# A change to a kernel

A Trainium2 kernel in Tile. Each change is traced through the code before it is run; then its result is given, and at the end why.

## The inputs

From the reference program:

~~~python
D_MODEL = 1024
BATCH = 1
SEQ = 512
DEPTH = 4
CTX_LEN = 256
GRID_W = 64
N_MIXERS = 3
N_CONV_LAYERS = (DEPTH + 2) // N_MIXERS
N_RWKV_LAYERS = (DEPTH + 1) // N_MIXERS
N_ATTN_LAYERS = DEPTH // N_MIXERS
CONV_WIDTH = 31
RWKV_HEAD = 64
RWKV_HEADS = D_MODEL // RWKV_HEAD
DECAY_LORA = 64
ICLR_LORA = 64
ATTN_HEAD = 128
ATTN_Q_HEADS = D_MODEL // 64
ATTN_KV_HEADS = ATTN_Q_HEADS // 2
ATTN_GROUP = ATTN_Q_HEADS // ATTN_KV_HEADS
ATTN_QW = ATTN_Q_HEADS * ATTN_HEAD
ATTN_KVW = ATTN_KV_HEADS * ATTN_HEAD
Q_BLOCK = 128
ROPE_THETA = 10000.0
AXIS_DIM = ATTN_HEAD // 2
NORM_EPS = 1e-6
LN_EPS = 1e-5
GN_EPS = 64e-5
kernel_name = "hybrid_conv_rwkv7_gqa_prefix_dit"
~~~

The reference program's inputs, by name, type and shape:

~~~text
x: float32 [1, 512, 1024]
c: float32 [1, 1024]
ctx: float32 [1, 256, 1024]
c_ctx: float32 [1024]
norm_g: float32 [4, 1024]
mod_w: float32 [4, 1024, 3072]
mod_b: float32 [4, 3072]
conv_w_in: float32 [2, 1024, 3072]
conv_dw: float32 [2, 31, 1024]
conv_db: float32 [2, 1024]
conv_ln_g: float32 [2, 1024]
conv_ln_b: float32 [2, 1024]
conv_w_out: float32 [2, 1024, 1024]
rwkv_mu: float32 [1, 6, 1024]
rwkv_w_r: float32 [1, 1024, 1024]
rwkv_w_k: float32 [1, 1024, 1024]
rwkv_w_v: float32 [1, 1024, 1024]
rwkv_w_g: float32 [1, 1024, 1024]
rwkv_w0: float32 [1, 2, 1024]
rwkv_w1: float32 [1, 2, 1024, 64]
rwkv_w2: float32 [1, 2, 64, 1024]
rwkv_a0: float32 [1, 2, 1024]
rwkv_a1: float32 [1, 2, 1024, 64]
rwkv_a2: float32 [1, 2, 64, 1024]
rwkv_k_k: float32 [1, 1024]
rwkv_k_a: float32 [1, 1024]
rwkv_r_k: float32 [1, 16, 64]
rwkv_ln_g: float32 [1, 1024]
rwkv_ln_b: float32 [1, 1024]
rwkv_w_o: float32 [1, 1024, 1024]
attn_w_in: float32 [1, 1024, 6144]
attn_q_g: float32 [1, 128]
attn_k_g: float32 [1, 128]
attn_w_out: float32 [1, 2048, 1024]
final_g: float32 [1024]
~~~

## The kernel

This version passes the check below. Parts that the changes do not touch are left out, as marked.

~~~python
from contextlib import ExitStack
import numpy as np
import concourse.bass as bass
import concourse.tile as tile
from concourse import mybir
F32 = mybir.dt.float32
F32R = mybir.dt.float32r
AF = mybir.ActivationFunctionType
ALU = mybir.AluOpType
AX = mybir.AxisListType
PSUM = bass.MemoryType.PSUM
DRAM = bass.MemoryType.DRAM
D = 1024
P = 128
NT = D // P
CTX = 256
SEQ = 512
TOK = CTX + SEQ
# ... lines 19 to 42 left out
class Trunk:
# ... lines 44 to 53 left out
    def vector_groups(self):
# ... lines 55 to 80 left out
        self.VT = self.cp.tile([P, r], F32, name="VT")
# ... lines 82 to 93 left out
            ps = self.ps_s.tile([P, 512], F32, tag="sm", name="vps")
# ... lines 95 to 108 left out
    def mm3(self, segs, w, x, kt, m0=0, m=P, k0=0, first=True, last=True):
        nc = self.nc
        (wh, wl), (xh, xl) = w, x
        for k in range(kt):
            for i, (a, b) in enumerate(((wh, xh), (wh, xl), (wl, xh))):
                for ps, ts in segs:
                    nc.tensor.matmul(ps, a[:, k, m0:m0 + m], b[k0 + k][:, ts],
                                     start=first and k == 0 and i == 0,
                                     stop=last and k == kt - 1 and i == 2)
    def modulation(self, i, w=512):
        nc = self.nc
        modT = self.modT[i]
        b = self.vbase[f"mod_b{i}"]
# ... lines 122 to 128 stand in the diff
                                  .rearrange("(k p) c -> p k c", p=P))
                for k in range(4):
                    nc.tensor.matmul(ps[32 * k:32 * k + 32, :w], self.sc[:, h * 4 + k, :], raw[:, k, :],
                                     start=h == 0, stop=h == 1)
# ... lines 133 to 139 stand in the diff
            nc.vector.tensor_tensor(out=modT[:, t, :], in0=pt[:, 0:2 * nq].rearrange("p (q t) -> p q t", t=2),
                                    in1=self.VT[:, b + t.start:b + t.stop].unsqueeze(2).to_broadcast([P, nq, 2]), op=ALU.add)
            if 2 * half <= n < 4 * half:
                h = slice(t.start - NT, t.stop - NT)
# ... lines 144 to 152 left out
        self.stat_ps = self.ps_b.tile([P, 1024], F32, tag="big", name="stat")
        self.stat_segs = [(0, CTX, SEQ)] if lat_only else [(0, CTX, SEQ), (512, 0, CTX)]
    def stat_add(self, m):
        nc = self.nc
        sq = self.scratch("sq")
        for o, t0, n in self.stat_segs:
# ... lines 159 to 161 left out
    def stat_end(self):
        nc = self.nc
        self.rpool = ExitStack()
        rp = self.rpool.enter_context(self.tc.tile_pool(name="rp", bufs=1, side="right"))
        self.R = R = rp.tile([P, TOK], F32, tag="R", name="R", bufs=1)
        for o, t0, n in self.stat_segs:
# ... lines 168 to 184 left out
    def conv_layer(self, i, j, lat_only, filler):
# ... lines 186 to 200 left out
        with tc.tile_pool(name="cv", bufs=1) as cv, tc.tile_pool(name="cd", bufs=1, space=DRAM) as cd:
# ... lines 202 to 207 left out
                ps = self.ps_b.tile([P, 1024], F32, tag="big", name="cps")
# ... lines 209 to 211 left out
            for m in range(NT):
                pb = project(1, m)
                pa = project(0, m)
# ... lines 215 to 237 left out
            for m in range(NT):
                pg = project(2, m)
                sg = cv.tile([P, TOK], F32, tag="sg", name="sg", bufs=2)
# ... lines 241 to 245 left out
            pm = self.ps_b.tile([P, 1024], F32, tag="big", name="pm")
            pq = self.ps_b.tile([P, 1024], F32, tag="big", name="pq")
            for m in range(NT):
                sq = self.tp.tile([P, 783], F32, tag="sq", name="sqy")
# ... lines 250 to 265 left out
            for m in range(NT):
                z = cv.tile([P, max(width, TOK)], F32, tag="yp", name="z", bufs=3)[:, :TOK]
                sg = cv.tile([P, TOK], F32, tag="sg", name="sg2", bufs=2)
# ... lines 269 to 280 left out
    def out_proj(self, i, w_out, y, segs):
# ... lines 282 to 284 left out
        for m in range(NT):
            w = self.wload(w_out[:, m * P:(m + 1) * P], NT, P, nc.gpsimd)
            ps = self.ps_b.tile([P, 1024], F32, tag="big", name="ops")
            self.mm3([(ps[:, 512 * s:512 * s + n], slice(t0, t0 + n)) for s, t0, n in segs], w, y, NT)
# ... lines 289 to 293 left out
                self.stat_add(m)
        if i < DEPTH - 1:
            self.stat_end()
# ... lines 297 to 303 stand in the diff
        self.dx = keep("dx")
        for m in range(NT):
            nc.sync.dma_start(self.dx[m][:, :CTX], self.xc[m])
            nc.sync.dma_start(self.dx[m][:, CTX:], self.xl[m])
        with tc.tile_pool(name="rk", bufs=1) as rk:
            self.T = [rk.tile([P, TOK], F32, name=f"T{d}", tag=f"T{d}") for d in range(2)]
            for d in range(2):
                z = slice(64, 128) if d == 0 else slice(0, 64)
# ... lines 312 to 316 left out
            for sl, h in ((0, slice(0, 64)), (1, slice(64, 128))):
# ... lines 318 to 320 left out
                nc.vector.tensor_scalar(out=self.MS[h, o + 1, :], in0=ka[h], scalar1=0.5, scalar2=None, op0=ALU.mult)
            self.KB = rk.tile([P, 2, NT], F32, name="KB")
            nc.vector.tensor_scalar(out=self.KB[:, 0, :], in0=ka, scalar1=-1.0, scalar2=2.0, op0=ALU.mult, op1=ALU.add)
# ... lines 324 to 334 stand in the diff
            nc.sync.dma_start(self.xc[m], self.dx[m][:, :CTX])
            nc.sync.dma_start(self.xl[m], self.dx[m][:, CTX:])
        with ExitStack() as c3:
            self.open_pools(c3)
            hp = c3.enter_context(tc.tile_pool(name="yp", bufs=1))
# ... lines 340 to 342 left out
            for k in range(NT):
                t = self.tp.tile([P, TOK + 1], F32, tag="gt", name="gt")
# ... lines 345 to 355 left out
            for m in range(NT):
                w = self.wload(I["rwkv_w_g"][0][:, m * P:(m + 1) * P], NT, P, nc.gpsimd)
                pg = self.ps_b.tile([P, 1024], F32, tag="big", name="pg")
# ... lines 359 to 363 left out
                bv = self.tp.tile([P, TOK], F32, tag="yb", name="yb")
                nc.sync.dma_start(bv, self.dbv[m])
                for o, t0, n in ((0, 0, CTX), (512, CTX, SEQ)):
                    pr = self.ps_s.tile([P, 512], F32, tag="sm", name="pr")
# ... lines 368 to 371 left out
                nc.gpsimd.tensor_tensor(out=y, in0=y, in1=bv, op=ALU.add)
                nc.vector.tensor_tensor(out=y, in0=y, in1=g, op=ALU.mult)
                nc.scalar.activation(yh[:, m, :], y, AF.Copy)
# ... lines 375 to 385 stand in the diff
        def norm(m):
            for z in (0, CTX + 1, W - 1):
                nc.gpsimd.memset(H[m][:, z:z + 1], 0.0)
            for s, o, t0, n in segs:
                hs = H[m][:, 1 + o:1 + o + n]
                nc.vector.scalar_tensor_tensor(out=hs, in0=self.xs(m, s), scalar=self.gs[i][:, m, s:s + 1],
                                               in1=self.R[:, t0:t0 + n], op0=ALU.mult, op1=ALU.mult)
                nc.scalar.activation(hs, hs, AF.Identity, bias=self.shift_c(i, m, s))
            t = self.tp.tile([P, 783], F32, tag="sq", name="nb")
            nc.gpsimd.tensor_tensor(out=t[:, :W - 2], in0=H[m][:, 0:W - 2], in1=H[m][:, 2:W], op=ALU.add)
            nc.vector.scalar_tensor_tensor(out=XX[m], in0=t[:, :W - 2], scalar=0.5, in1=H[m][:, 1:W - 1],
# ... lines 397 to 403 stand in the diff
                                           in1=H[k][:, 1:W - 1], op0=ALU.mult, op1=ALU.add)
        def plain(n, k, tag="mt"):
            t = self.tp.tile([P, 783], F32, tag=tag, name=tag, bufs=1 if tag == "mt" else 2)[:, :W - 2]
# ... lines 407 to 422 left out
        mk, mv, mr = (Mix(n) for n in (2, 3, 0))
# ... lines 424 to 429 left out
        fp = c1.enter_context(tc.tile_pool(name="f1", bufs=1))
        self.mark("L1lora")
        def project(w, x):
            ps = self.ps_b.tile([P, 1024], F32, tag="big", name="pps")
            self.mm3([(ps[:, 0:CTX], slice(0, CTX)), (ps[:, 512:1024], slice(CTX + 1, CTX + 1 + SEQ))], w, x, NT)
            return ps
        psegs = [(0, 0, CTX), (512, CTX, SEQ)]
        def evac(dst, ps, f):
            for o, t0, n in psegs:
                f(dst[:, t0:t0 + n], ps[:, o:o + n], t0, n)
        def lora(n, name, done):
# ... lines 441 to 447 stand in the diff
                    nc.tensor.matmul(ps[:, o:o + n_], wr[:, k, :], t[:, t0:t0 + n_], start=k == 0, stop=k == NT - 1)
                if k == NT - 1:
                    done(ps)
                if k % 2:
                    yield
        def wcol(name, m):
            return self.wload(I[name][0][:, m * P:(m + 1) * P], NT, P, nc.vector)
        def phase(label, name, x, nxt, body, post, ahead):
            self.mark(label)
            for m in range(NT):
                w = ahead.pop(0)
                if m + 2 < NT:
                    ahead.append(wcol(name, m + 2))
                ps = project(w, (x.h, x.l))
                st = body(m, ps)
                for f in fillers[:1]:
                    if next(f, f) is f:
                        fillers.pop(0)
                if nxt is not None:
                    nxt.step()
                if m:
                    post(m - 1, prev)
                prev = st
            return lambda: post(NT - 1, prev)
        HA, HB = slice(0, 64), slice(64, 128)
        AL = fp.tile([P, TOK], F32, name="AL")
        def decay_done(ps):
# ... lines 475 to 477 left out
        def rate_done(ps):
            evac(AL, ps, lambda d, p, t0, n: nc.scalar.activation(d, p, AF.Copy))
        def gate_lerp():
            for k in range(NT):
                nc.sync.dma_start(self.dgx[k], plain(5, k))
                yield
        fillers = [lora(1, "rwkv_w1", decay_done), lora(4, "rwkv_a1", rate_done),
                   mod3, gate_lerp()]
        ahead = [wcol("rwkv_w_k", 0), wcol("rwkv_w_k", 1)]
        A2 = fp.tile([P, D], F32, name="A2")
        nc.sync.dma_start(A2, I["rwkv_a2"][0].rearrange("d l c -> (d l) c"))
        def k_body(m, ps):
            k = self.tp.tile([P, TOK], F32, tag="t", name="k")
            evac(k, ps, lambda d, p, t0, n: nc.scalar.activation(d, p, AF.Copy))
            for n, h in ((1, HA), (0, HB)):
                nc.sync.dma_start(self.dF[m][h, n, :], k[h])
            kp = fp.tile([P, TOK], F32, tag="f0", name="kp", bufs=2)
            nc.gpsimd.tensor_scalar(out=kp, in0=k, scalar1=self.vec("k_k")[:, m:m + 1], scalar2=0.0, op0=ALU.mult, op1=ALU.add)
            sq = self.tp.tile([P, TOK], F32, tag="sq", name="ksq")
            nc.scalar.activation(sq, kp, AF.Square)
# ... lines 498 to 504 stand in the diff
                nc.scalar.activation(rn[:, t0:t0 + n], pn[:, o:o + n], AF.Sqrt, bias=self.eps_k)
            nc.vector.reciprocal(rn, rn)
# ... lines 507 to 531 stand in the diff
                    nc.tensor.matmul(pa[:, o:o + n], A2[w, m * P:(m + 1) * P], AL[w, t0:t0 + n], start=True, stop=True)
                    nc.scalar.activation(t[:, t0:t0 + n], pa[:, o:o + n], AF.Tanh, scale=0.5,
                                         bias=self.a0h[:, d * NT + m:d * NT + m + 1])
                nc.sync.dma_start(self.dF[m][:, 4 + d, :], t)
                ta.append(t)
            k = self.tp.tile([P, TOK], F32, tag="mt2", name="kl", bufs=1)
            for n, h in ((1, HA), (0, HB)):
                nc.sync.dma_start(k[h], self.dF[m][h, n, :])
            q = self.tp.tile([P, TOK], F32, tag="sq", name="q")
            nc.vector.scalar_tensor_tensor(out=q, in0=k, scalar=self.vec("r_k")[:, m:m + 1], in1=r, op0=ALU.mult, op1=ALU.mult)
            u = fp.tile([P, TOK], F32, tag="f2", name="u")
            nc.gpsimd.tensor_tensor(out=u, in0=ta[0], in1=ta[1], op=ALU.add)
            nc.vector.tensor_scalar(out=u, in0=u, scalar1=self.KB[:, 1, m:m + 1], scalar2=self.KB[:, 0, m:m + 1],
                                    op0=ALU.mult, op1=ALU.add)
# ... lines 546 to 603 stand in the diff
            Rw = RW[2 * d + p % 2]
            if h == 0:
                z = 64 if d == 0 else 0
                cc = slice(p * P, (p + 1) * P)
# ... lines 608 to 614 stand in the diff
            pz = sm("pz")
            for j in range(3):
# ... lines 617 to 623 stand in the diff
            yield
            pc = sm("pc")
# ... lines 626 to 636 stand in the diff
                yield
                share.tensor_tensor(out=F[:, sl, :], in0=F[:, sl, :], in1=M, op=ALU.mult)
# ... lines 639 to 658 stand in the diff
            G["R", h, d], G["DC", h, d], G["BK", h, d] = R, DC, BK
# ... lines 660 to 666 stand in the diff
                if u % 2 == 0:
                    pg[u] = sm("pg").rearrange("p (e c) -> p e c", c=2 * P)
                nc.tensor.matmul(pg[u - u % 2][:, u % 2, :], BK[:, u].rearrange("p s t -> p (s t)"), ARP[:, :, u, :], start=True, stop=True)
            def mask(u):
                nc.vector.tensor_tensor(out=GM[:, :, u:u + 2, :].rearrange("p g e c -> p e g c"),
# ... lines 672 to 683 left out
            mask(2)
            gram(4)
# ... lines 686 to 692 stand in the diff
                pt[u] = sm("pt").rearrange("p (e c) -> p e c", c=P)
                for e in range(3):
                    nc.tensor.transpose(pt[u][:, e, :], BK[:, u + e].rearrange("p s t -> p (s t)"), ident)
            mask(4)
            u0 = (h * 2 + d) * NQ
            for hd, rows in ((0, A), (1, B)):
                r0, g = hd * C, 2 * hd
                nc.sync.dma_start(G["gw"][hd][:, u0:u0 + NQ], GM[r0:r0 + 32, g])
                nc.sync.dma_start(G["gn"][hd][:, u0:u0 + NQ], GM[r0 + 32:r0 + C, g, :, 32:C])
                nc.sync.dma_start(GM[rows, g], G["A", h, d][rows])
            turn(0)
            yield
            nc.scalar.activation(BKT[:, 0:3, :], pt[0][:, 0:3], AF.Copy)
            turn(3)
            yield
# ... lines 708 to 721 stand in the diff
            yield
            for d in range(2):
                for w0, n in ((0, 4), (4, 3)):
                    pt = aux("pv").rearrange("p (e c) -> p e c", c=P)
                    for e in range(n):
                        w = w0 + e
                        nc.tensor.transpose(pt[:, e, :], V[:, w * C:(w + 2) * C], ident)
                    yield
                    na = min(n, NQ - w0)
                    nc.vector.tensor_copy(VT[B, d, w0:w0 + na, 0:C], pt[B, 0:na, 0:C])
                    b0 = 1 if w0 == 0 else 0
                    nc.scalar.activation(VT[A, d, w0 + b0 - 1:w0 + n - 1, C:2 * C], pt[A, b0:n, C:2 * C], AF.Copy)
                    if d == 0 and w0:
# ... lines 735 to 760 stand in the diff
                yield
                nc.vector.tensor_tensor(out=Ti[0:96, j + 1:32, 0:c], in0=Ti[0:96, j + 1:32, 0:c], in1=o, op=ALU.add)
                yield
            nc.vector.tensor_copy(inst[0:96], Ti[0:96].rearrange("p a b -> p b a"))
            td = ds.tile([4, 24, 32, 32], F32, tag="td", name="td")
# ... lines 766 to 772 stand in the diff
                    nc.sync.dma_start(TP[rows], td[hb].rearrange("u s t -> s u t"))
                c0 = (hb % 2) * 32
                nc.sync.dma_start(Tt[rows, :, c0:c0 + 32], ttd[hb].rearrange("u s t -> s u t"))
            G["TP"] = TP
            yield
        def inverse64(p, G):
            X = TP = G["TP"]
            Tt, LO = G["Tt"], G["LO"]
# ... lines 781 to 790 left out
            def keep(g):
                for r0 in (32, 96):
                    r = slice(r0, r0 + 32)
                    nc.vector.tensor_copy(X[r, g * 12:g * 12 + 12, :], px[g][r, 0:384].rearrange("p (u c) -> p u c", c=32))
            def right(g):
# ... lines 796 to 801 left out
            def store(g):
                for r0 in (0, 64):
                    r = slice(r0, r0 + 32)
                    nc.scalar.activation(Tt[r, g * 12:g * 12 + 12, 32:64], px[g][r, 0:384].rearrange("p (u c) -> p u c", c=32), AF.Copy)
            for g in range(2):
                yield from left(g)
                yield
                keep(g)
                yield
                yield from right(g)
                yield
                store(g)
# ... lines 814 to 828 stand in the diff
                if i:
# ... lines 830 to 839 stand in the diff
                tu = (h * 2 + d) * NQ + q
                for own in (A, B):
                    nc.tensor.matmul(pc[own, 1, :], Tt[own, tu, :], Z[own], start=True, stop=True)
                yield
                nc.scalar.activation(VT[A, d, q, 0:C], pc[A, 1, :], AF.Copy)
                nc.scalar.activation(VT[B, d, q, C:2 * C], pc[B, 1, :], AF.Copy)
                yield
                if i < 11:
                    for hd, own in ((0, A), (1, B)):
                        nc.tensor.matmul(pc[own, 2, :], BKT[:, q, hc(hd)], VT[:, d, q, hc(hd)], start=True, stop=True)
# ... lines 850 to 869 left out
        def centre(p, G):
            O = G["O"]
            n = CTX
            pm, sq = {}, {}
            os = [O[:, t * n:(t + 1) * n] for t in range(3)]
            def mean(t):
                pm[t] = aux("gm")
                nc.tensor.matmul(pm[t][:, :n], self.blk, os[t], start=True, stop=True)
# ... lines 878 to 884 stand in the diff
                nc.tensor.matmul(pm[t][0:2, :n], blk2, sq[t], start=True, stop=True)
            def keep(t):
                vr = sq[t][0:2]
                nc.scalar.activation(vr, pm[t][0:2, :n], AF.Copy, scale=1.0 / C)
                nc.sync.dma_start(self.dvar[2 * p:2 * p + 2, t * n:(t + 1) * n], vr)
            for unit in ((mean, 0), (take, 0), (mean, 1), (take, 1, square, 0), (), (var, 0), (keep, 0, square, 1), (mean, 2),
                         (take, 2), (var, 1), (keep, 1, square, 2), (), (var, 2), (keep, 2)):
# ... lines 892 to 896 left out
        def named(g, label):
            while True:
                self.mark(label)
                try:
                    v = next(g)
                except StopIteration:
                    return
                yield v
# ... lines 905 to 915 left out
        def stream():
            for n in range(-2, len(quarters)):
                for s in range(18):
                    for slots, g in ((GRAMS, gg[n:n + 1] if n >= 0 else []), (FEATS, fg[n + 1:n + 2]), (DECAYS, fg[n + 2:n + 3])):
                        if s in slots and g:
# ... lines 921 to 926 stand in the diff
        IB, IE = 7, 49
        def side(p):
            nxt = 0 <= p + 1 < NT
            G = GS[p + 1] if nxt else None
            early, late = {}, {}
            def run(g, slots, plan):
                for s in slots:
                    plan.setdefault(s, []).append(lambda g=g: next(g, None))
            if nxt:
# ... lines 936 to 945 left out
                run(i64, I64A, late)
            if 0 <= p < NT:
                run(GS[p]["i64"], I64B, late)
            if 1 <= p < NT:
                run(named(centre(p - 1, GS[p - 1]), f"centre{p - 1}"), CEN, late)
            for s in range(72):
                for plan in (early, late):
                    for f in plan.get(s, ()):
                        f()
# ... lines 955 to 962 stand in the diff
                for s in range(72 if p < NT else LAG):
                    c = chain.get(p if s >= LAG else p - 1)
                    if c:
                        next(c[s % 2])
                    next(Y)
                    if c:
                        next(c[s % 2])
                    next(X, None)
                    next(Y)
            for _ in named(centre(NT - 1, GS[NT - 1]), f"centre{NT - 1}"):
                pass
    def open_x(self):
        self.xpool = ExitStack()
        self.xcpool = ExitStack()
        xp = self.xpool.enter_context(self.tc.tile_pool(name="xp", bufs=1, side="right"))
        self.xl = [xp.tile([P, SEQ], F32, name=f"xl{m}", tag=f"xl{m}") for m in range(NT)]
        xc = self.xcpool.enter_context(self.tc.tile_pool(name="xcp", bufs=1, side="right"))
        self.xc = [xc.tile([P, CTX], F32, name=f"xc{m}", tag=f"xc{m}") for m in range(NT)]
    def xs(self, m, s):
        return self.xc[m] if s else self.xl[m]
    def open_pools(self, c):
        self.ps_b = c.enter_context(self.tc.tile_pool(name="ps_b", bufs=3, space=PSUM))
        self.ps_s = c.enter_context(self.tc.tile_pool(name="ps_s", bufs=2, space=PSUM))
        self.wp = c.enter_context(self.tc.tile_pool(name="wp", bufs=3))
# ... lines 987 to 992 stand in the diff
        for m in range(NT):
            self.nc.sync.dma_start(self.dumps[name][m * P:(m + 1) * P, :], self.xs(m, s))
    def build(self, ctx):
        nc, tc, I = self.nc, self.tc, self.I
        self.cp = cp = ctx.enter_context(tc.tile_pool(name="const", bufs=1))
        C = cp.tile([P, C_END], F32, name="C")
# ... lines 999 to 1010 left out
        self.sc = self.scpool.enter_context(tc.tile_pool(name="scp", bufs=1, side="right")).tile([P, NT, 32], F32, name="sc")
# ... lines 1012 to 1015 left out
        with ExitStack() as c0:
# ... lines 1017 to 1023 left out
            with tc.tile_pool(name="vr", bufs=8) as self.vp, tc.tile_pool(name="xin", bufs=3) as xin:
# ... lines 1025 to 1031 left out
                rp = self.rpool.enter_context(tc.tile_pool(name="rp", bufs=1, side="right"))
                self.R = rp.tile([P, TOK], F32, tag="R", name="R", bufs=1)
                st = xin.tile([P, TOK // P], F32, name="st", tag="st", bufs=1)
                rps = self.ps_b.tile([P, 1024], F32, tag="big", name="rps")
                for t in range(TOK // P):
# ... lines 1037 to 1042 left out
                        ps = self.ps_s.tile([P, 512], F32, tag="sm", name="xps")
# ... lines 1044 to 1049 left out
                    sq = xin.tile([P, D], F32, name="sq", bufs=1)
# ... lines 1051 to 1065 left out
            def fill():
# ... lines 1067 to 1075 left out
        with tc.tile_pool(name="dr", bufs=1, space=DRAM) as dr:
# ... lines 1077 to 1093 left out
    def final(self, c3):
        nc, tc = self.nc, self.tc
        self.mark("final")
        fp = c3.enter_context(tc.tile_pool(name="fp", bufs=2))
# ... lines 1098 to 1100 left out
            ps = self.ps_b.tile([P, D], F32, tag="big", name="fps")
# ... lines 1102 to 1110 left out
    def attn_layer(self, i):
        nc, tc, I = self.nc, self.tc, self.I
        HD, QW, KVW = 128, 2048, 1024
        SCALE = HD ** -0.5
        w_in, w_out = I["attn_w_in"][0], I["attn_w_out"][0]
        with ExitStack() as c:
            self.ps_b = c.enter_context(tc.tile_pool(name="aps_b", bufs=2, space=PSUM))
            sm = c.enter_context(tc.tile_pool(name="aps_s", bufs=1, space=PSUM))
# ... lines 1119 to 1123 left out
            wp = c.enter_context(tc.tile_pool(name="awp", bufs=3))
            self.wp, self.raw_bufs = wp, 1
            pp = c.enter_context(tc.tile_pool(name="app", bufs=4))
            self.scratch = lambda tag: pp.tile([P, TOK], F32, tag="P", name=tag)
            PJ = lambda name: sm.tile([P, 512], F32, tag="pj", name=name, bufs=2)
# ... lines 1129 to 1132 left out
            ahead = {("k", 0): halves(QW)}
# ... lines 1134 to 1195 left out
            def turned(raw, tiles, hd, hi, lo):
                pt = PJ("kt").rearrange("p (e c) -> p e c", c=P)
# ... lines 1198 to 1201 left out
            def keys(g):
# ... lines 1203 to 1206 left out
                ws = ahead.pop(("k", g), None) or halves(QW + g * 256)
# ... lines 1208 to 1221 left out
            def values(g):
                self.mark(f"L2v{g}")
                ws = halves(QW + KVW + g * 256)
# ... lines 1225 to 1230 left out
            def queries(g, kv):
# ... lines 1232 to 1235 left out
                ws = halves(g * 512 + kv * 256)
# ... lines 1237 to 1260 left out
            def out(g):
                if g == 3:
                    self.stat_begin(True)
                OG = [st8["O", 4 * g + n] for n in range(4)]
# ... lines 1265 to 1276 left out
            def scores(N, pair):
# ... lines 1278 to 1280 left out
                for qt in (2 * pair, 2 * pair + 1):
                    qs = slice(qt * P, (qt + 1) * P)
                    ps = self.ps_b.tile([P, 1024], F32, tag="big", name="sps")
# ... lines 1284 to 1286 left out
                    st = ap.tile([P, 4], F32, tag="st", name="st", bufs=4)
# ... lines 1288 to 1294 left out
            def attend(N, pair):
# ... lines 1296 to 1298 left out
                if pair == 0:
                    st8["O", N] = tuple(ap.tile([P, SEQ], F32R, tag=f"OG{e}{N % 4}", name="OG") for e in range(2))
                po = sm.tile([P, 256], F32, tag="po", name="po", bufs=1)
                for k2 in range(3):
                    pt = sm.tile([P, 4, P], F32, tag="pt", name="ptp", bufs=1)
# ... lines 1304 to 1306 left out
                            nc.tensor.transpose(pt[:, 2 * e + q, :], st8["P", N, 2 * pair + q][:, kt * P:(kt + 1) * P], self.ident)
# ... lines 1308 to 1316 left out
                nc.vector.scalar_tensor_tensor(out=og, in0=po, scalar=0.5, in1=st8["G", N][:, cc], op0=ALU.mult, op1=ALU.mult)
# ... lines 1318 to 1375 left out
~~~

## The check

Each version is built for the chip and then run in the instruction-level simulator with its race detector on. The run must end, and the outputs must be finite and agree with the reference within bounds. A version can fail by a data race, a semaphore race, a deadlock, NaN or inf, wrong values, a read of memory that it has not written, or a refusal by the build. The simulator fills memory that was never written with NaN and refuses most reads of bytes that still belong to an earlier tile. Tile gives a tile its slot at its first write; tiles of one tag take their slots in the order in which the code first writes them, while other ready work may be reordered; a deadlock over slots is found when the kernel is built.

## Change 1, to the kernel above

~~~diff
--- before.py
+++ after.py
@@ -122,7 +122,7 @@
         half, nq = D // 2 // w, w // P
         order = [x * 2 * half + y for h in range(2) for x in (0, 1) for y in range(h * half, h * half + half)]
         for n in order + list(range(4 * half, 6 * half)):
-            ps = self.ps_s.tile([P, 512], F32, tag="sm", name="mps")
+            ps, pt = self.mod_ps()
             for h in range(2):
                 raw = self.mp.tile([P, 4, w], F32, tag="mraw", name="mraw", bufs=self.mbufs)
                 nc.sync.dma_start(raw, self.I["mod_w"][i][h * 512:(h + 1) * 512, n * w:(n + 1) * w]
@@ -133,7 +133,7 @@
                 yield
             row = self.mp.tile([P, w], F32, tag="mrow", name="mrow")
             nc.scalar.activation(row, ps[:, :w], AF.Copy)
-            pt = self.ps_s.tile([P, 512], F32, tag="sm", name="mpt")
+            pt = pt()
             for q in range(nq):
                 nc.tensor.matmul(pt[:, 2 * q:2 * q + 2], row[:, q * P:(q + 1) * P], self.pick, start=True, stop=True)
             t = slice(nq * n, nq * n + nq)
@@ -297,7 +297,7 @@
     def rwkv_layer(self, i, dr):
         nc, tc, I = self.nc, self.tc, self.I
         keep = lambda n: [dr.tile([P, TOK], F32, name=f"{n}{m}", tag=f"{n}{m}") for m in range(NT)]
-        self.dv, self.dbv, self.dy = (keep(n) for n in ("dv", "dbv", "dy"))
+        self.dv, self.db, self.dbv, self.dy = (keep(n) for n in ("dv", "db", "dbv", "dy"))
         self.dgx = [dr.tile([P, TOK + 1], F32, name=f"dgx{m}", tag=f"dgx{m}") for m in range(NT)]
         self.dF = [dr.tile([P, 6, TOK], F32, name=f"dF{m}", tag=f"dF{m}") for m in range(NT)]
         self.dvar = dr.tile([2 * NT, TOK], F32, name="dvar", tag="dvar")
@@ -324,11 +324,15 @@
             nc.vector.tensor_scalar(out=self.KB[:, 1, :], in0=ka, scalar1=0.5, scalar2=None, op0=ALU.mult)
             self.a0h = rk.tile([P, 2 * NT], F32, name="a0h")
             nc.vector.tensor_scalar(out=self.a0h, in0=self.vec("a0", 2), scalar1=0.5, scalar2=None, op0=ALU.mult)
+            cv = ExitStack()
+            self.ps_b = cv.enter_context(tc.tile_pool(name="ps_v", bufs=2, space=PSUM))
+            self.wp = cv.enter_context(tc.tile_pool(name="wpv", bufs=3))
+            self.vt = cv.enter_context(tc.tile_pool(name="vt", bufs=1))
+            self.raw_bufs = 2
             with ExitStack() as c1:
-                self.open_pools(c1)
-                self.rwkv_features(i, c1)
+                vproj = self.rwkv_features(i, c1, cv)
             with ExitStack() as c2:
-                self.rwkv_scan(c2)
+                self.rwkv_scan(c2, cv, vproj)
         self.mark("L1y")
         self.open_x()
         for m in range(NT):
@@ -375,11 +379,19 @@
                 nc.vector.tensor_tensor(out=yl[:, m, :], in0=y, in1=yh.bitcast(F32)[:, m, :], op=ALU.subtract)
             self.out_proj(i, I["rwkv_w_o"][0], ([yh[:, m, :] for m in range(NT)], [yl[:, m, :] for m in range(NT)]),
                           self.segs_of(False))
-    def rwkv_features(self, i, c1):
+    def rwkv_features(self, i, c1, cv):
         nc, tc, I = self.nc, self.tc, self.I
+        W, MB = TOK + 3, 8
+        xp = cv.enter_context(tc.tile_pool(name="x1", bufs=MB))
+        self.tp = c1.enter_context(tc.tile_pool(name="tp1", bufs=2))
+        ps_x = c1.enter_context(tc.tile_pool(name="ps_x", bufs=1, space=PSUM, side="right"))
+        both = lambda tag, name: ps_x.tile([P, 1024], F32, tag=tag, name=name)
+        def mod_ps():
+            t = both("fill", "mps")
+            return t[:, 0:512], lambda: t[:, 512:1024]
+        self.mod_ps = mod_ps
         hp = c1.enter_context(tc.tile_pool(name="h1", bufs=1))
         self.mark("L1norm")
-        W, MB = TOK + 3, 9
         H = [hp.tile([P, W], F32, name=f"H{m}", tag=f"H{m}") for m in range(NT)]
         XX = [hp.tile([P, W - 2], F32, name=f"XX{m}", tag=f"XX{m}") for m in range(NT)]
         segs = [(0, CTX + 1, CTX, SEQ), (1, 0, 0, CTX)]
@@ -397,7 +409,6 @@
                                            op0=ALU.mult, op1=ALU.subtract)
         self.mp, self.mbufs = c1.enter_context(tc.tile_pool(name="mp1", bufs=1)), 1
         mod3 = self.modulation(DEPTH - 1, 256)
-        xp = c1.enter_context(tc.tile_pool(name="x1", bufs=MB))
         mu = self.vec("mu", 6)
         def lerp(t, n, k):
             nc.vector.scalar_tensor_tensor(out=t, in0=XX[k], scalar=mu[:, n * NT + k:n * NT + k + 1],
@@ -441,7 +452,7 @@
             wr = fp.tile([P, NT, P], F32, tag="lw", name="lraw")
             for d in range(2):
                 nc.sync.dma_start(wr[:, :, 64 * d:64 * d + 64], I[name][0][d].rearrange("(k p) c -> p k c", p=P))
-            ps = self.ps_b.tile([P, 1024], F32, tag="big", name="lps")
+            ps = both("fill", "lps")
             for k in range(NT):
                 t = plain(n, k)
                 for o, t0, n_ in ((0, 0, CTX), (512, CTX + 1, SEQ)):
@@ -498,7 +509,7 @@
             return kp, sq
         def k_post(m, st):
             kp, sq = st
-            pn = self.ps_b.tile([P, 1024], F32, tag="big", name="pn")
+            pn = both("post", "pn")
             rn = fp.tile([P, TOK], F32, tag="f1", name="rn")
             for o, t0, n in psegs:
                 nc.tensor.matmul(pn[:, o:o + n], self.blk, sq[:, t0:t0 + n], start=True, stop=True)
@@ -507,25 +518,17 @@
             nc.gpsimd.tensor_tensor(out=kp, in0=kp, in1=rn, op=ALU.mult)
             for n, h in ((0, HA), (1, HB), (2, slice(0, P))):
                 nc.sync.dma_start(self.dF[m][h, n, :], kp[h])
-        last = phase("L1k", "rwkv_w_k", mk, mv, k_body, k_post, ahead)
-        ahead = [wcol("rwkv_w_v", 0), wcol("rwkv_w_v", 1)]
-        def v_body(m, ps):
-            v = self.tp.tile([P, TOK], F32, tag="t", name="v")
-            evac(v, ps, lambda d, p, t0, n: nc.scalar.activation(d, p, AF.Copy))
-            nc.sync.dma_start(self.dv[m], v)
+        last = phase("L1k", "rwkv_w_k", mk, mr, k_body, k_post, ahead)
+        ahead = [wcol("rwkv_w_r", 0), wcol("rwkv_w_r", 1)]
+        def r_body(m, ps):
             if m == 0:
                 last()
-        def none(m, st):
-            pass
-        phase("L1v", "rwkv_w_v", mv, mr, v_body, none, ahead)
-        ahead = [wcol("rwkv_w_r", 0), wcol("rwkv_w_r", 1)]
-        def r_body(m, ps):
             r = self.tp.tile([P, TOK], F32, tag="t", name="r")
             evac(r, ps, lambda d, p, t0, n: nc.scalar.activation(d, p, AF.Copy))
             nc.sync.dma_start(self.dF[m][:, 3, :], r)
             ta = []
             for d in range(2):
-                pa = self.ps_b.tile([P, 1024], F32, tag="big", name="pa")
+                pa = both("post", "pa")
                 w = slice(64 * d, 64 * d + 64)
                 t = fp.tile([P, TOK], F32, tag=f"f{d}", name=f"ta{d}", bufs=2 - d)
                 for o, t0, n in psegs:
@@ -546,58 +549,93 @@
             nc.vector.tensor_tensor(out=q, in0=q, in1=u, op=ALU.mult)
             return q
         def r_post(m, q):
-            pb = self.ps_b.tile([P, 1024], F32, tag="big", name="pb")
-            v = self.tp.tile([P, TOK], F32, tag="mt2", name="vl", bufs=1)
-            nc.sync.dma_start(v, self.dv[m])
-            bv = fp.tile([P, TOK], F32, tag="f3", name="bv")
+            pb = both("post", "pb")
+            b = fp.tile([P, TOK], F32, tag="f3", name="b")
             for o, t0, n in psegs:
                 nc.tensor.matmul(pb[:, o:o + n], self.blk, q[:, t0:t0 + n], start=True, stop=True)
-                nc.vector.tensor_tensor(out=bv[:, t0:t0 + n], in0=pb[:, o:o + n], in1=v[:, t0:t0 + n], op=ALU.mult)
-            nc.sync.dma_start(self.dbv[m], bv)
-        last2 = phase("L1r", "rwkv_w_r", mr, None, r_body, r_post, ahead)
+                nc.scalar.activation(b[:, t0:t0 + n], pb[:, o:o + n], AF.Copy)
+            nc.sync.dma_start(self.db[m], b)
+        last2 = phase("L1r", "rwkv_w_r", mr, mv, r_body, r_post, ahead)
+        ws = [wcol("rwkv_w_v", 0), wcol("rwkv_w_v", 1)]
+        def v_tile(m):
+            w = ws.pop(0)
+            ps = self.ps_b.tile([P, 1024], F32, tag="big", name="vps")
+            for k in range(NT):
+                self.mm3([(ps[:, 0:CTX], slice(0, CTX)), (ps[:, 512:1024], slice(CTX + 1, CTX + 1 + SEQ))], [a[:, k:k + 1] for a in w],
+                         ([mv.h[k]], [mv.l[k]]), 1, first=k == 0, last=k == NT - 1)
+                if k == 0 and m + 2 < NT:
+                    ws.append(wcol("rwkv_w_v", m + 2))
+                if k < NT - 1:
+                    yield
+            b = self.vt.tile([P, TOK], F32, tag="b", name="b")
+            nc.sync.dma_start(b, self.db[m])
+            v = self.vt.tile([P, TOK], F32, tag="v", name="v")
+            evac(v, ps, lambda d, p, t0, n: nc.scalar.activation(d, p, AF.Copy))
+            nc.sync.dma_start(self.dv[m], v)
+            nc.gpsimd.tensor_tensor(out=b, in0=b, in1=v, op=ALU.mult)
+            nc.sync.dma_start(self.dbv[m], b)
+            yield
+        def v_rest():
+            for m in range(1, NT):
+                yield from v_tile(m)
+        first = v_tile(0)
+        for _ in range(NT - 1):
+            next(first)
         last2()
+        for _ in first:
+            pass
         for f in fillers:
             for _ in f:
                 pass
         self.scpool.close()
-    def rwkv_scan(self, c2):
+        return v_rest()
+    def rwkv_scan(self, c2, cv, vproj):
         nc, tc = self.nc, self.tc
         C = 64
         HF = 384
         NQ = 6
         EH = -float(np.exp(-0.5))
-        tr = c2.enter_context(tc.tile_pool(name="tr", bufs=1))
-        sc = c2.enter_context(tc.tile_pool(name="scn", bufs=2))
+        NE = 4
         ds = c2.enter_context(tc.tile_pool(name="dsc", bufs=2, space=DRAM))
-        ps = c2.enter_context(tc.tile_pool(name="pscan", bufs=1, space=PSUM))
+        early = c2.enter_context(tc.tile_pool(name="scn", bufs=1, side="right"))
+        pearly = c2.enter_context(tc.tile_pool(name="pscan", bufs=1, space=PSUM, side="right"))
+        late = {}
+        def open_late():
+            cv.close()
+            late["s"] = c2.enter_context(tc.tile_pool(name="scl", bufs=1))
+            late["p"] = c2.enter_context(tc.tile_pool(name="psl", bufs=1, space=PSUM))
+            late["V"] = V = late["s"].tile([P, HF + 2 * C], F32, name="V", tag="V")
+            nc.gpsimd.memset(V[:, 0:C], 0.0)
+            nc.gpsimd.memset(V[:, C + HF:], 0.0)
+        def ring(tag, n, bufs):
+            r = n % bufs
+            shape = {"GM": [P, 4, NQ, C], "BKT": [P, NQ, P], "R": [P, NQ, C], "Tt": [P, 24, C]}[tag]
+            return (early if r < (1 if tag == "Tt" else NE + (tag == "R")) else late["s"]).tile(shape, F32, tag=f"{tag}{r}", name=tag)
         ident = self.ident
         A, B = slice(0, 64), slice(64, 128)
         self.mark("L1scan")
-        RW = [sc.tile([P, P], F32, name=f"RW{d}{e}", tag=f"RW{d}{e}", bufs=1) for d in range(2) for e in range(2)]
+        RW = [early.tile([P, P], F32, name=f"RW{d}{e}", tag=f"RW{d}{e}", bufs=1) for d in range(2) for e in range(2)]
         for d in range(2):
             z = slice(64, 128) if d == 0 else slice(0, 64)
             for e in range(2):
                 nc.gpsimd.memset(RW[2 * d + e][z], 0.0)
-        ARP = sc.tile([P, 4, NQ, C], F32, name="ARP", tag="ARP", bufs=1)
+        ARP = early.tile([P, 4, NQ, C], F32, name="ARP", tag="ARP", bufs=1)
         nc.gpsimd.memset(ARP[A, 2:4], 0.0)
         nc.gpsimd.memset(ARP[B, 0:2], 0.0)
-        V = sc.tile([P, HF + 2 * C], F32, name="V", tag="V", bufs=1)
-        nc.gpsimd.memset(V[:, 0:C], 0.0)
-        nc.gpsimd.memset(V[:, C + HF:], 0.0)
-        blk2 = sc.tile([P, 2], F32, name="blk2", tag="blk2", bufs=1)
+        blk2 = early.tile([P, 2], F32, name="blk2", tag="blk2", bufs=1)
         nc.vector.tensor_copy(blk2, self.blk[:, ::C])
         def pieces(h, d):
             if d == 0:
                 return [(0, h * HF, HF)]
             return [(0, CTX + HF, HF - CTX), (HF - CTX, 0, CTX)] if h == 0 else [(0, CTX, HF)]
         def sm(name, tag="sm", bufs=3):
-            return ps.tile([P, 512], F32, tag=tag, name=name, bufs=bufs)
+            return pearly.tile([P, 512], F32, tag=tag, name=name, bufs=bufs)
         def aux(name):
             return sm(name, "aux", 1)
         ch = lambda a: a.rearrange("p (q t) -> p q t", t=C)
         def feats(p, h, d, G):
             share = nc.vector if 4 * p + 2 * h + d < NSH else nc.gpsimd
-            F = tr.tile([P, 3, HF], F32, tag="F", name="F", bufs=2)
+            F = early.tile([P, 3, HF], F32, tag="F", name="F", bufs=2)
             for o, t0, w in pieces(h, d):
                 nc.sync.dma_start(F[:, 0:2, o:o + w], self.dF[p][:, 0:2, t0:t0 + w])
                 nc.sync.dma_start(F[:, 2, o:o + w], self.dF[p][:, 4 + d, t0:t0 + w])
@@ -608,7 +646,7 @@
                 nc.sync.dma_start(Rw[z:z + 1], self.I["rwkv_w0"][0][d:d + 1, cc])
                 nc.sync.dma_start(Rw[64 * d:64 * d + 64], self.I["rwkv_w2"][0][d][:, cc])
             yield
-            KR = tr.tile([P, 2, HF], F32, tag="KR", name="KR")
+            KR = early.tile([P, 2, HF], F32, tag="KR", name="KR")
             for o, t0, w in pieces(h, d):
                 nc.sync.dma_start(KR[:, :, o:o + w], self.dF[p][:, 2:4, t0:t0 + w])
             fv = [(x if d == 0 else x[:, ::-1]) for x in (F[:, 0, :], F[:, 1, :], KR[:, 0, :], KR[:, 1, :])]
@@ -617,7 +655,7 @@
                 nc.tensor.matmul(pz[:, j * P:(j + 1) * P], self.T[d][:, h * HF + j * P:h * HF + (j + 1) * P], Rw,
                                  start=True, stop=True)
             yield
-            sg = tr.tile([P, HF], F32, tag="sg", name="sg")
+            sg = early.tile([P, HF], F32, tag="sg", name="sg")
             nc.scalar.activation(sg, pz[:, :HF], AF.Tanh, scale=0.5)
             yield
             nc.vector.tensor_scalar(out=sg, in0=sg, scalar1=0.5, scalar2=0.5, op0=ALU.mult, op1=ALU.add)
@@ -626,11 +664,11 @@
             for j in range(3):
                 nc.tensor.matmul(pc[:, j * P:(j + 1) * P], sg[:, j * P:(j + 1) * P], self.tri, start=True, stop=True)
             yield
-            Dt = tr.tile([P, NQ, C + 1], F32, tag="Dt", name="Dt")
+            Dt = early.tile([P, NQ, C + 1], F32, tag="Dt", name="Dt")
             nc.gpsimd.memset(Dt[:, :, 0:1], 1.0)
             nc.scalar.activation(Dt[:, :, 1:], ch(pc[:, :HF]), AF.Exp, scale=EH)
             yield
-            iD = tr.tile([P, HF], F32, tag="iD", name="iD")
+            iD = early.tile([P, HF], F32, tag="iD", name="iD")
             for sl, M in ((0, iD), (1, F[:, 2, :])):
                 nc.gpsimd.tensor_scalar(out=M, in0=F[:, 2, :], scalar1=self.MS[:, 2 * sl + 1, p:p + 1],
                                         scalar2=self.MS[:, 2 * sl, p:p + 1], op0=ALU.mult, op1=ALU.add)
@@ -639,20 +677,20 @@
                 yield
                 if sl == 0:
                     nc.scalar.activation(iD, pc[:, :HF], AF.Exp, scale=-EH)
-                    DC = sc.tile([P, NQ], F32, tag="DC", name="DC", bufs=12)
+                    DC = early.tile([P, NQ], F32, tag="DC", name="DC", bufs=12)
                     nc.vector.tensor_copy(DC.unsqueeze(2), Dt[:, :, C:])
                     yield
-            G["A", h, d] = Ah = sc.tile([P, NQ, C], F32, tag="A", name="A", bufs=2)
+            G["A", h, d] = Ah = early.tile([P, NQ, C], F32, tag="A", name="A", bufs=2)
             nc.gpsimd.tensor_tensor(out=Ah, in0=ch(fv[2]), in1=Dt[:, :, 0:C], op=ALU.mult)
             yield
-            R = sc.tile([P, NQ, C], F32, tag="R", name="R", bufs=11)
+            R = ring("R", 4 * p + 2 * h + d, 11)
             nc.gpsimd.tensor_tensor(out=R, in0=ch(fv[3]), in1=Dt[:, :, 1:], op=ALU.mult)
             yield
             for x, src in ((0, Ah), (1, R)):
                 for hd, rows in ((0, A), (1, B)):
                     nc.scalar.activation(ARP[rows, 2 * hd + x], src[rows], AF.Copy)
                 yield
-            BK = tr.tile([P, NQ, 2, C], F32, tag="BK", name="BK")
+            BK = early.tile([P, NQ, 2, C], F32, tag="BK", name="BK")
             share.tensor_tensor(out=BK[:, :, 0, :], in0=ch(fv[0]), in1=ch(iD), op=ALU.mult)
             yield
             share.tensor_tensor(out=BK[:, :, 1, :], in0=ch(fv[1]), in1=ch(iD), op=ALU.mult)
@@ -660,7 +698,7 @@
             yield
         def grams(p, h, d, G):
             BK = G["BK", h, d]
-            GM = sc.tile([P, 4, NQ, C], F32, tag="GM", name="GM", bufs=10)
+            GM = ring("GM", 4 * p + 2 * h + d, 10)
             G["GM", h, d] = GM
             pg = {}
             def gram(u):
@@ -686,7 +724,7 @@
             yield
             gram(5)
             yield
-            BKT = sc.tile([P, NQ, P], F32, tag="BKT", name="BKT", bufs=10)
+            BKT = ring("BKT", 4 * p + 2 * h + d, 10)
             G["BKT", h, d] = BKT
             pt = {}
             def turn(u):
@@ -708,14 +746,14 @@
             nc.scalar.activation(BKT[:, 3:6, :], pt[3][:, 0:3], AF.Copy)
             yield
         def values(p, h, G):
-            VT = sc.tile([P, 2, NQ, P], F32, tag="VT", name="VT", bufs=3)
+            VT = late["s"].tile([P, 2, NQ, P], F32, tag="VT", name="VT", bufs=3)
             G["VT", h] = VT
-            pend = None
+            V = late["V"]
             for d in range(2):
                 if d == 0:
-                    dst = V[:, C:C + HF]
+                    dst = late["V"][:, C:C + HF]
                 else:
-                    Vr = tr.tile([P, HF], F32, tag="Vr", name="Vr")
+                    Vr = late["s"].tile([P, HF], F32, tag="Vr", name="Vr")
                     dst = Vr
                 for o, t0, w in pieces(h, d):
                     nc.sync.dma_start(dst[:, o:o + w], self.dv[p][:, t0:t0 + w])
@@ -735,26 +773,26 @@
                         nc.scalar.activation(V[:, C:C + HF], Vr[:, ::-1], AF.Copy)
                     yield
         def load_inverse(G):
-            G["inst"] = inst = tr.tile([P, 32, 32], F32, tag="inst", name="inst")
+            G["inst"] = inst = early.tile([P, 32, 32], F32, tag="inst", name="inst")
             for hd in range(2):
                 nc.sync.dma_start(inst[hd * 48:hd * 48 + 24], G["gw"][hd][:, :, 0:32].rearrange("s u t -> u s t"))
                 nc.sync.dma_start(inst[hd * 48 + 24:hd * 48 + 48], G["gn"][hd].rearrange("s u t -> u s t"))
         def inverse(p, G):
             inst = G["inst"]
-            G["LO"] = LO = tr.tile([P, 24, 32], F32, tag="LO", name="LO")
+            G["LO"] = LO = early.tile([P, 24, 32], F32, tag="LO", name="LO")
             for hd in range(2):
                 nc.sync.dma_start(LO[hd * C:hd * C + 32], G["gw"][hd][:, :, 32:C])
-            Ti = tr.tile([P, 32, 32], F32, tag="Ti", name="Ti")
+            Ti = early.tile([P, 32, 32], F32, tag="Ti", name="Ti")
             nc.gpsimd.memset(Ti[0:96], 0.0)
             nc.gpsimd.memset(Ti[0:96].rearrange("p a b -> p (a b)")[:, ::33], 1.0)
-            Tt = sc.tile([P, 24, C], F32, tag="Tt", name="Tt")
+            Tt = ring("Tt", p, 2)
             G["Tt"] = Tt
             for hb in (1, 3):
                 nc.gpsimd.memset(Tt[hb * 32:(hb + 1) * 32, :, 0:32], 0.0)
             yield
             for j in range(31):
                 n, c = 31 - j, j + 1
-                tm = tr.tile([P, 256], F32, tag="tm", name="tm")
+                tm = early.tile([P, 256], F32, tag="tm", name="tm")
                 o = tm[0:96, 0:n * c].rearrange("p (a b) -> p a b", b=c)
                 nc.vector.tensor_tensor(out=o, in0=inst[0:96, j, j + 1:32].unsqueeze(2).to_broadcast([96, n, c]),
                                         in1=Ti[0:96, j, 0:c].unsqueeze(1).to_broadcast([96, n, c]), op=ALU.mult)
@@ -766,7 +804,7 @@
             ttd = ds.tile([4, 24, 32, 32], F32, tag="ttd", name="ttd")
             nc.sync.dma_start(td.rearrange("a u s t -> (a u) s t"), Ti[0:96])
             nc.sync.dma_start(ttd.rearrange("a u s t -> (a u) s t"), inst[0:96])
-            TP = tr.tile([P, 24, 32], F32, tag="TP", name="TP")
+            TP = early.tile([P, 24, 32], F32, tag="TP", name="TP")
             for hb in range(4):
                 rows = slice(hb * 32, (hb + 1) * 32)
                 if hb % 2 == 0:
@@ -814,15 +852,15 @@
                 yield
         def scan(p, d, G):
             if d == 0:
-                G["O"] = sc.tile([P, TOK], F32, tag="O", name="O")
+                G["O"] = late["s"].tile([P, TOK], F32, tag="O", name="O", bufs=2)
             O, Tt = G["O"], G["Tt"]
             for i in range(12):
                 h, q = divmod(i, NQ)
                 VT, GM, R, BKT = (G["VT", h], *(G[n, h, d] for n in ("GM", "R", "BKT")))
                 dc = G["DC", h, d][:, q:q + 1]
                 hc = lambda hd: slice(hd * C, (hd + 1) * C)
-                pc = ps.tile([P, 3, C], F32, tag=f"c{d}", name=f"c{d}")
-                pO = ps.tile([P, C], F32, tag=f"o{d}", name=f"o{d}")
+                pc = late["p"].tile([P, 3, C], F32, tag=f"c{d}", name=f"c{d}")
+                pO = late["p"].tile([P, C], F32, tag=f"o{d}", name=f"o{d}")
                 for hd, own, oth in ((0, A, B), (1, B, A)):
                     rows = oth if i == 0 else slice(0, P)
                     nc.tensor.matmul(pc[own, 0, :], GM[rows, 2 * hd, q, :], VT[rows, d, q, hc(hd)], start=True, stop=True)
@@ -830,10 +868,10 @@
                     for hd, own in ((0, A), (1, B)):
                         nc.tensor.matmul(pO[own, :], VT[own, d, q, hc(hd)], R[own, q, :], start=True, stop=False)
                 yield
-                Z = sc.tile([P, C], F32, tag=f"Z{d}", name="Z", bufs=1)
+                Z = late["s"].tile([P, C], F32, tag=f"Z{d}", name="Z", bufs=1)
                 nc.scalar.activation(Z, pc[:, 0, :], AF.Copy)
                 if 0 < i < 11:
-                    SD = sc.tile([P, C], F32, tag=f"SD{d}", name="SD", bufs=1)
+                    SD = late["s"].tile([P, C], F32, tag=f"SD{d}", name="SD", bufs=1)
                     nc.scalar.activation(SD[A], VT[A, d, q, 0:C], AF.Copy, scale=dc[A])
                     nc.gpsimd.tensor_scalar(out=SD[B], in0=VT[B, d, q, C:2 * C], scalar1=dc[B], scalar2=0.0, op0=ALU.mult, op1=ALU.add)
                 yield
@@ -878,7 +916,7 @@
             def take(t):
                 nc.vector.scalar_tensor_tensor(out=os[t], in0=pm[t][:, :n], scalar=-1.0 / C, in1=os[t], op0=ALU.mult, op1=ALU.add)
             def square(t):
-                sq[t] = tr.tile([P, n], F32, tag="osq", name="osq")
+                sq[t] = late["s"].tile([P, n], F32, tag="osq", name="osq")
                 nc.scalar.activation(sq[t], os[t], AF.Square)
             def var(t):
                 pm[t] = aux("gv")
@@ -921,6 +959,7 @@
                             next(g[0])
                     yield
         LAG = 4
+        VSPAN = 6 * 18
         I64A, I64B = [63, 64, 66, 68, 69, 71], [2, 3, 5, 7, 8, 10]
         VAL0, VAL1 = [33, 36, 37, 39, 40, 42, 43, 45, 46], [47, 50, 51, 53, 54, 56, 57, 59, 60]
         CEN = [12, 13, 15, 16, 18, 19, 21, 22, 24, 25, 27, 28, 30, 31, 33, 34]
@@ -955,8 +994,12 @@
                     yield
         with tc.manual_schedule(engines={nc.tensor.engine, nc.vector.engine, nc.scalar.engine, nc.gpsimd.engine}):
             X = stream()
-            for _ in range(6 * 18):
+            vp = named(vproj, "L1v")
+            for n in range(VSPAN):
+                for _ in range((n + 1) * 56 // VSPAN - n * 56 // VSPAN):
+                    next(vp)
                 next(X)
+            open_late()
             chain = {p: [named(scan(p, d, GS[p]), f"scan{p}") for d in range(2)] for p in range(NT)}
             for p in range(-1, NT + 1):
                 Y = side(p)
@@ -987,6 +1030,8 @@
         self.tp = c.enter_context(self.tc.tile_pool(name="tp", bufs=2))
         self.raw_bufs = 2
         self.scratch = lambda tag: self.tp.tile([P, TOK], F32, tag=tag, name=tag)
+        half = lambda: self.ps_s.tile([P, 512], F32, tag="sm", name="mps")
+        self.mod_ps = lambda: (half(), half)
     def dump_x(self, name, s):
         if name not in self.dumps:
             return
~~~

### Trace

1. The diff, in order.
 - `modulation`: `ps` and `pt` now come from `self.mod_ps()`. In the features they are the two halves of one two-bank tile of tag "fill".
 - `rwkv_layer`: adds the DRAM tiles `self.db`. Opens stack `cv` with PSUM `ps_v` (two buffers), `wpv` and `vt`.
 - `rwkv_features`: pool "x1" moves to `cv` with MB 8 instead of 9. Adds PSUM `ps_x`, tags "fill" and "post".
 - `lora`, `k_post`, `r_body`, `r_post`: their PSUM moves to those tags.
 - Phases: "L1v" is removed, "L1r" directly follows "L1k", and v becomes the generator `v_tile`.
 - `r_post`: stores the product sum `b` into `self.db`; `v_tile` multiplies it by v.
 - `rwkv_scan`: tiles are split over `early` (right side) and `late` (after `cv.close()`). `ring` picks the pool.
 - The stream's first 108 steps carry the rest of v.

2. PSUM banks. A [P, 1024] F32 tile is 4096 bytes, two banks. In the features `ps_v` takes 2 x 2 = 4 and `ps_x` takes two tags x 2 = 4, which makes 8. In the scan's lead-in `ps_v` still holds 4 and `pscan` has "sm" 3 plus "aux" 1, so 8 again. After `cv.close()` the tags c0, c1, o0, o1 take 4. The Trainium skill's PSUM page gives 8 banks per partition, so each stage fits exactly. In `modulation`, `ps` is `t[:, 0:512]` and `pt` is `t[:, 512:1024]`, which are different banks, so the second group's start does not clear bits of the first.

3. Does the v generator deliver exactly 56 steps? One `v_tile` yields after k = 0..6, which is 7, and once at the end, so 8. `v_rest` covers m = 1..7, so 7 x 8 = 56. The loop's differences of `n * 56 // 108` sum to 56. The last store of `dv[7]` precedes the last yield, so all the code of v is issued by then. For m = 0, `for _ in range(NT - 1)` takes 7 yields, then `last2()` writes `db[7]`, and `for _ in first` runs the rest. `db[0]` was stored by `r_post(0)` in phase trip m = 1, so its reader comes later. The accumulation in `v_tile` uses `first=k == 0`, `last=k == NT - 1` with kt 1: start falls on k = 0, i = 0 and stop on k = 7, i = 2. Closed.

4. Does any early step touch `late` before it is opened? 108 steps are n = -2..3. Grams run for n = 0..3, so `r` is 0..3, below NE = 4. Features reach quarter n + 1 = 4 for their later part, and R's bound is NE + 1 = 5, so `r` = 4 is early. "Tt" with p = 0 is early too. `values`, `scan` and `square` take `late["s"]`, and `side` and the chains run after `open_late()`. Those lookups succeed.

5. The buffer count 8. A mix of 8 tiles fits 8 slots; the next mix's first tile then waits for the previous mix's last projection at m = 7. With 9 the tenth tile had that same wait. `Mix` is in lines left out, so its exact tags cannot be followed; nothing printed shows a cycle.

6. Removing phase "L1v" also removes 8 draws on `fillers`. Who still writes what the r phase reads? `phase` runs, per m: `ps = project(...)`, `st = body(m, ps)`, then `for f in fillers[:1]: if next(f, f) is f: fillers.pop(0)`. That is one draw per trip, after the body. The list begins `lora(1, "rwkv_w1", decay_done), lora(4, "rwkv_a1", rate_done)`.

7. One `lora` by hand. Its loop is k = 0..7 with `if k % 2: yield`, and `done(ps)` at k = 7 before that yield. Draw 1 does k = 0, 1; draw 2 does 2, 3; draw 3 does 4, 5; draw 4 does 6, 7 and `done`; draw 5 returns the exhausted marker and pops it. No yield precedes the loop. Popping does not draw the next generator in that trip, since `fillers[:1]` is a copy of one element.

8. Draws over phase "L1k":
 - m = 0..3: `lora(1)` runs, with `decay_done` at m = 3.
 - m = 4: pop only.
 - m = 5: `lora(4)` k = 0, 1.
 - m = 6: k = 2, 3.
 - m = 7: k = 4, 5.
 `rate_done` has not run when the phase ends. It needs the ninth draw.

9. Who reads `AL` next? `rate_done` is its only printed writer: `evac(AL, ps, ...)`. The r phase begins with m = 0: `project`, then `r_body(0, ps)`. That body issues `nc.tensor.matmul(pa[:, o:o + n], A2[w, m * P:(m + 1) * P], AL[w, t0:t0 + n], start=True, stop=True)`. The ninth draw, which does k = 6, 7 and writes `AL`, comes only after `body` returns.

10. Can something else fill `AL` first? Inside `r_body(0)` the added `last()` is `k_post(7)`, which touches `kp`, `sq`, `pn`, `rn` and `dF`, not `AL`. The wcol calls between the phases only load weights. Lines 424 to 429 come before `AL` is made. In the old order "L1v" gave draws 9 to 16 before r began, and draw 9 wrote `AL`. Now no draw stands between. Reordering cannot help: the dependence is taken in code order, so the later write waits behind this read rather than feeding it.

11. Trips m = 1..7 of r read `AL` after the write and are right; only m = 0 is not. `self.T`, written by `decay_done`, is used in the scan and was complete at m = 3. `mod3` and `gate_lerp` are drained after `v_tile(0)`, before `scpool.close()`.

12. Forecast. The fault of steps 8 to 10 follows from fixed counts and is met on every schedule: the first rate matmul of the r phase reads a tile that nothing has written. NaN or a build complaint would be the same fault seen elsewhere, but the nearest description is a read of never-written memory. The space, bank and generator checks gave nothing that comes earlier.

Verdict before the run: it reads memory that it has not written, or goes out of bounds (chance of passing: 4 in 100).

### Result

The version read memory that it had not written, or went out of bounds.

~~~text
RuntimeError: Attempt to read data for sbuf tensor AL_3540 (id: 409) accessed memory that's uninitialized
~~~

## Trying a fix

Steps 8 to 10 found it: the tile AL_3540 is AL, which the first rate matmul of r_body(0) reads before the ninth filler draw has issued rate_done. The repair must finish lora(4) between the two phases; at that point it heads fillers, so one pop and a drain suffice.

~~~diff
--- before.py
+++ after.py
@@ -520,4 +520,6 @@
                 nc.sync.dma_start(self.dF[m][h, n, :], kp[h])
         last = phase("L1k", "rwkv_w_k", mk, mr, k_body, k_post, ahead)
+        for _ in fillers.pop(0):
+            pass
         ahead = [wcol("rwkv_w_r", 0), wcol("rwkv_w_r", 1)]
         def r_body(m, ps):
~~~

After eight draws lora(4) has issued k = 0 to 5; the drain issues k = 6, 7 and rate_done, so AL is written in code order before any read. No tile or buffer is added. mod3 then starts at m = 0 of the r phase and is drained later as before. The remaining risk is a second fault that the early stop hid, in the long scan behind the moved value projection. Chance of passing: 80 in 100.

The patched version passed the check.

The run confirms that `AL` is written in time and shows no second fault; the patched version was not run on a chip. The patch cures the fault. It gives up interleaving the end of `lora(4)` with phase trips. "must finish lora(4) between the two phases" is too strict: in `phase`, the filler draw moved before `st = body(m, ps)` would issue draw 9 before `r_body(0, ps)` reads.

## Why change 1 failed

The deciding rule comes from the code and the message: a tile's write must precede its read in code order. In the passing kernel phase "L1v" protected these lines, since its first trip supplied draw 9 before "L1r". A chip would be harmed too: by the code the matmul takes whatever bytes lie there, and the result is stored to `self.dF[0]` (not run).

The trace in hindsight. Steps 8 to 10 decided it. The failing run confirms the tensor and the kind of failure; the exact matmul is likely, not named. Step 5 rested on the left-out lines of `Mix`, and step 11's claim that `decay_done` writes `self.T` rested on left-out lines too. The patched version keeps `MB` at 8, the bank split, the 56 steps of v and the `late` lookups, and its pass shows, for the check only, that these parts of steps 2 to 5 hide no second fault.

To carry over. When a phase that also advances background generators is removed or moved, recount the draws, including the one spent on finding a generator exhausted. Check that each generator's writes are issued before the first read of what they write; a generator whose results are read only later may finish later, as `mod3` and `gate_lerp` do here.
